# Two-layer trunk: retention with gated recurrence, sparse attention, gated feed-forward, RMS norms

A Trainium2 kernel in Tile, and a series of changes to it. Each change is traced through the code, then its result is given.

The residual for 256 tokens stays in SBUF as `xres`, with features on partitions and tokens along the free dimension. Weights stream in by DMA as a list of `Job` entries; ScalarE and VectorE split each weight piece and each projection input into a high and a low float32r part, and TensorE adds three of the four products in PSUM accumulators. Generators in `running` and `late` evacuate the accumulators and carry out norms, retention, recurrence, attention and gating between the matmul pieces, with buffers handed out from the `narrow` and `wide` slots and Tile generating the semaphores. The last down projection makes the activations the stationary operand, so its sums come out with tokens on partitions; `turn_residual` transposes `xres` into `xt` to match, and `add_tokens` adds, normalises and stores. Projection inputs are stored with even tokens before odd ones, and `both_moving` interleaves them again for the other projections.

## The inputs

The reference program's inputs, by name, type and shape:

~~~text
x: float32 [1, 256, 2048]
norm_mix: float32 [2, 2048]
norm_ffn: float32 [2, 2048]
e_w_in: float32 [1, 2048, 6144]
e_ret_gn: float32 [1, 1024]
e_conv_w: float32 [1, 4, 1024]
e_conv_b: float32 [1, 1024]
e_gate_a_w: float32 [1, 8, 128, 128]
e_gate_a_b: float32 [1, 1024]
e_gate_x_w: float32 [1, 8, 128, 128]
e_gate_x_b: float32 [1, 1024]
e_lambda: float32 [1, 1024]
e_w_out: float32 [1, 2048, 2048]
o_w_in: float32 [1, 2048, 4176]
o_w_out: float32 [1, 2048, 2048]
rel_bias: float32 [32, 16]
ffn_w_gu: float32 [2, 2048, 11264]
ffn_conv_w: float32 [2, 3, 5632]
ffn_conv_b: float32 [2, 5632]
ffn_w_down: float32 [2, 5632, 2048]
final_norm: float32 [2048]
~~~

## The kernel

This version passes the check below.

~~~python
import math
from collections import deque
from contextlib import ExitStack, contextmanager, nullcontext
import concourse.bass as bass
import concourse.tile as tile
from concourse import mybir
from concourse._compat import with_exitstack
F32 = mybir.dt.float32
F32R = mybir.dt.float32r
AF = mybir.ActivationFunctionType
ALU = mybir.AluOpType
AX = mybir.AxisListType
P = 128
T = 256
D = 2048
KT = D // P
DFF = 5632
FT = DFF // P
NQ = 4
QT = FT // NQ
RH = 8
RD = 128
NB = 8
AH = 16
KVH = 4
G = AH // KVH
IH = 16
ID = 64
TOPK = 64
BUCKETS = 32
MAXDIST = 128
EPS = 1e-6
NEG = -1e30
SCALE = RD ** -0.5
WSCALE = IH ** -0.5 * ID ** -0.5
GELU_C = 2.0 * math.sqrt(2.0 / math.pi)
OUT_LATE0 = (7, 15)
OUT_LATE1 = (14, 15)
GROUP = 4
LEAD = 4
WARM = 18
PMM = 5
DELAY = 2
LAST_MARK = 2 * LEAD + 1
NARROW = 24
WIDE = 8
PROJ0 = []
for _h in range(RH - 2):
    PROJ0 += [(_c, _h) for _c in "vqkrgy"]
PROJ0 += [(_c, _h) for _h in (RH - 2, RH - 1) for _c in "vqkr"]
PROJ0 += [(_c, _h) for _h in (RH - 2, RH - 1) for _c in "gy"]
PROJ0_COL = {"q": 0, "k": RH, "v": 2 * RH, "g": 3 * RH, "r": 4 * RH, "y": 4 * RH + NB}
PROJ1 = [("i", 0)] + [("a", j) for j in range(8)] + [("k", j) for j in range(KVH)] + \
        [("v", j) for j in range(KVH)] + [("q", j) for j in range(AH)]
PROJ1_COL = {"q": 0, "k": AH, "v": AH + KVH, "a": AH + 2 * KVH}
VEC = {}
_n = 0
for _name, _w in (("mix0", KT), ("ffn0", KT), ("mix1", KT), ("ffn1", KT), ("fin", KT), ("gn", RH),
                  ("cw", 4 * NB), ("cb", NB), ("ba", NB), ("bx", NB), ("lam", NB),
                  ("fw0", 3 * FT), ("fb0", FT), ("fw1", 3 * FT), ("fb1", FT)):
    VEC[_name] = (_n, _w)
    _n += _w
NVEC = _n
class Job:
    def __init__(self, src, mms, post=None, barrier=None, width=P, held=False):
        self.width = width
        self.held = held
        self.src = src
        self.mms = mms
        self.post = post
        self.barrier = barrier
@with_exitstack
def trunk_kernel(ctx: ExitStack, tc: tile.TileContext, a):
    nc = tc.nc
    keep = ctx.enter_context(tc.tile_pool(name="keep", bufs=1))
    wraw = ctx.enter_context(tc.tile_pool(name="wraw", bufs=4))
    whi = ctx.enter_context(tc.tile_pool(name="whi", bufs=4))
    wlo = ctx.enter_context(tc.tile_pool(name="wlo", bufs=4))
    small = ctx.enter_context(tc.tile_pool(name="small", bufs=3))
    pmm = ctx.enter_context(tc.tile_pool(name="pmm", bufs=PMM, space=bass.MemoryType.PSUM))
    pss = ctx.enter_context(tc.tile_pool(name="pss", bufs=8 - PMM, space=bass.MemoryType.PSUM))
    dram = ctx.enter_context(tc.tile_pool(name="dram", bufs=1, space=bass.MemoryType.DRAM))
    xres = keep.tile([P, KT, T], F32, name="xres")
    xs = keep.tile([P, KT, 2 * T], F32R, name="xs")
    act = [keep.tile([P, QT, 2 * T], F32R, name=f"act{i}") for i in range(2)]
    rs = keep.tile([P, T], F32, name="rs")
    rtok = keep.tile([P, 2], F32, name="rtok")
    ssq = keep.tile([P, T], F32, name="ssq")
    vec = keep.tile([P, NVEC], F32, name="vec")
    ident = keep.tile([P, P], F32, name="ident")
    ones = keep.tile([P, P], F32, name="ones")
    mhalf = keep.tile([P, 2], F32, name="mhalf")
    gpad = [keep.tile([P, T + 2], F32, name=f"gpad{i}") for i in range(2)]
    def mixsrc(k):
        return (act[0][:, k, :] if k < 8 else act[1][:, k - 8, :])
    def col(name, i):
        o, w = VEC[name]
        return vec[:, o + i:o + i + 1]
    narrow = keep.tile([P, NARROW, T], F32, name="narrow")
    wide = keep.tile([P, WIDE, 3 * P], F32, name="wide")
    squares = wide.rearrange("p n c -> p (n c)").rearrange("p (m t) -> p m t", t=T)
    slots = [narrow[:, i, :] for i in range(NARROW)]
    free = {T: deque(slots), 3 * P: deque(wide[:, i, :] for i in range(WIDE))}
    spare = deque(act[i][:, j, :] for i in range(2) for j in range(KT // 2, QT))
    def new(w=T):
        return free[w].popleft()
    def done(*tiles):
        for t in tiles:
            free[t.shape[-1]].append(t)
    def high(v):
        return v.rearrange("p (two c h) -> p two c h", two=2, c=2)[:, :, 0, :]
    def low(v):
        return v.rearrange("p (two c h) -> p two c h", two=2, c=2)[:, :, 1, :]
    def parity(v):
        return v.rearrange("p (h two) -> p two h", two=2)
    def both_moving(v):
        return v.rearrange("p (two c h) -> p c h two", two=2, c=2)
    def high_moving(v):
        return both_moving(v)[:, 0]
    def weights_moving(v):
        return v.rearrange("p (two n) -> p n two", two=2)
    def tokens(v, b, c):
        o = (2 * b + c) * P
        return v[:, o:o + P]
    def split(dst, src):
        nc.scalar.activation(high(dst), parity(src), AF.Copy)
        nc.vector.tensor_tensor(low(dst), parity(src), high(dst).bitcast(F32), op=ALU.subtract)
    def split_plain(dst, src):
        nc.scalar.activation(dst[:, 0:T], src, AF.Copy)
        nc.vector.tensor_tensor(dst[:, T:2 * T], src, dst[:, 0:T].bitcast(F32), op=ALU.subtract)
    def total(ps, out):
        t = new()
        with behind(LAST_MARK) if state["start"] else nullcontext():
            nc.scalar.activation(t, ps[:, T:2 * T], AF.Copy)
            nc.vector.tensor_tensor(out, ps[:, 0:T], t, op=ALU.add)
        done(t)
    state = {"rs": False, "turn": True, "start": True}
    running = []
    late = []
    cuts, marks = {}, {}
    @contextmanager
    def behind(piece=None):
        with ExitStack() as order:
            for ins in marks.get(piece, cuts).values():
                order.enter_context(tc.issue_after(ins))
            yield
    @contextmanager
    def in_order():
        with behind():
            traced = nc.cur_bb.bb.instructions
            n = len(traced)
            yield
        for ins in traced[n:]:
            if ins.engine in (nc.scalar.engine, nc.vector.engine):
                cuts[ins.engine] = ins
    def advance(queue):
        for g in list(queue):
            try:
                next(g)
            except StopIteration:
                queue.remove(g)
    def settle():
        while running:
            before = len(running)
            state["turn"] = True
            advance(running)
            if len(running) == before:
                advance(late)
    def norm_input(m, gname):
        x = xs[:, m, :]
        with in_order() if gname == "mix0" else nullcontext():
            nc.scalar.activation(high(x), parity(xres[:, m, :]), AF.Copy, scale=col(gname, m))
            nc.vector.scalar_tensor_tensor(low(x), parity(xres[:, m, :]), col(gname, m),
                                           high(x).bitcast(F32), op0=ALU.mult, op1=ALU.subtract)
    def norm_first():
        for m in range(0, KT, 4):
            yield
            if m == 0:
                yield
            o = 4 + m % 8 if m else 0
            with behind():
                nc.scalar.activation(squares[:, o:o + 4, :], xres[:, m:m + 4, :], AF.Square)
                if m:
                    nc.vector.tensor_tensor(squares[:, 0:4, :], squares[:, 0:4, :], squares[:, o:o + 4, :], op=ALU.add)
        yield
        with behind():
            nc.vector.tensor_tensor(squares[:, 0:2, :], squares[:, 0:2, :], squares[:, 2:4, :], op=ALU.add)
            nc.vector.tensor_tensor(ssq, squares[:, 0, :], squares[:, 1, :], op=ALU.add)
        yield
        yield
        yield from norm_scale(0, 2)
    def norm_square(m):
        s = ssq if m == 0 else new()
        nc.scalar.activation(s, xres[:, m, :], AF.Square)
        if m > 0:
            nc.gpsimd.tensor_tensor(ssq, ssq, s, op=ALU.add)
            done(s)
    ready = [0]
    def first_tiles(n):
        for m in range(ready[0], n):
            norm_input(m, "mix0")
        ready[0] = max(ready[0], n)
    def norm_scale(delay, pause=1):
        for _ in range(delay):
            yield
        ps = pss.tile([P, 2], F32, name="ps_n", tag="ps")
        for b in range(2):
            nc.tensor.matmul(ps[:, b:b + 1], lhsT=ssq[:, b * P:(b + 1) * P], rhs=ones[:, 0:1],
                             start=True, stop=True)
        ms = small.tile([P, 2], F32, name="ms")
        nc.vector.tensor_scalar(ms, ps, 1.0 / D, EPS, op0=ALU.mult, op1=ALU.add)
        nc.gpsimd.tensor_tensor(rtok, ms, mhalf, op=ALU.pow)
        dg = new()
        for b in range(2):
            nc.vector.tensor_scalar(dg[:, b * P:(b + 1) * P], ident, rtok[:, b:b + 1], None, op0=ALU.mult)
        for _ in range(pause):
            yield
        pb = pss.tile([P, T], F32, name="ps_b", tag="ps")
        nc.tensor.matmul(pb, lhsT=ones, rhs=dg, start=True, stop=True)
        nc.scalar.activation(rs, pb, AF.Copy)
        done(dg)
        state["rs"] = True
    def residual(m, ps, gname):
        nc.vector.tensor_tensor(xres[:, m, :], xres[:, m, :], ps[:, 0:T], op=ALU.add)
        nc.vector.tensor_tensor(xres[:, m, :], xres[:, m, :], ps[:, T:2 * T], op=ALU.add)
        if gname:
            norm_input(m, gname)
            norm_square(m)
            if m == KT - 1:
                state["rs"] = False
                late.append(norm_scale(DELAY))
        return
        yield
    jobs = []
    acc = {}
    def bank(key):
        if key not in acc:
            acc[key] = pmm.tile([P, 2 * T], F32, name="acc", tag="acc")
        return acc[key]
    def simple(src, key, rhs, n, post, barrier=None):
        jobs.append(Job(src, [(key, rhs(k), k == 0, k == n - 1) for k in range(n)], post, barrier))
    L0 = {}
    def rotate(dst, f):
        s = new()
        nc.scalar.activation(s[0:64], f[64:128], AF.Copy)
        nc.scalar.activation(s[64:128], f[0:64], AF.Copy)
        t = new()
        nc.vector.tensor_tensor(t, f, L0["cos"], op=ALU.mult)
        nc.gpsimd.tensor_tensor(s, s, L0["sin"], op=ALU.mult)
        nc.vector.tensor_tensor(dst, t, s, op=ALU.add)
        done(s, t)
    def fold_rotary():
        nc.vector.tensor_tensor(L0["cos"], L0["rot"][:, 0:T], rs, op=ALU.mult)
        nc.vector.tensor_tensor(L0["sin"], L0["rot"][:, T:2 * T], rs, op=ALU.mult)
    def wait_rs():
        while not (state["rs"] and state["turn"]):
            yield
        state["turn"] = False
    def to_tokens(f, out, scaled):
        pt = pss.tile([P, T], F32, name="ps_t", tag="ps")
        for b in range(2):
            nc.tensor.transpose(pt[:, b * P:(b + 1) * P], f[:, b * P:(b + 1) * P], ident)
        for b in range(2):
            nc.scalar.activation(out[:, b * P:(b + 1) * P], pt[:, b * P:(b + 1) * P], AF.Copy,
                                 scale=rtok[:, b:b + 1] if scaled else 1.0)
    def post_v0(h):
        def gen(ps):
            f = new()
            total(ps, f)
            yield from wait_rs()
            yield
            yield
            L0["v", h] = new()
            to_tokens(f, L0["v", h], True)
            done(f)
        return gen
    def post_q0(h):
        def gen(ps):
            f = new()
            total(ps, f)
            yield from wait_rs()
            if h == 0:
                fold_rotary()
            L0["q", h] = new()
            rotate(L0["q", h], f)
            done(f)
        return gen
    def post_k0(h):
        def gen(ps):
            f = new()
            total(ps, f)
            yield from wait_rs()
            kr = new()
            rotate(kr, f)
            done(f)
            dec = new(3 * P)
            nc.sync.dma_start(dec, a["decay"][h])
            yield
            yield
            yield
            q = L0.pop(("q", h))
            sp = pss.tile([P, 3 * P], F32, name="ps_s", tag="ps")
            nc.tensor.matmul(sp[:, 0:T], lhsT=kr[:, 0:P], rhs=q, start=True, stop=True)
            nc.tensor.matmul(sp[:, T:3 * P], lhsT=kr[:, P:T], rhs=q[:, P:T], start=True, stop=True)
            sc = new(3 * P)
            nc.vector.tensor_tensor(sc, sp, dec, op=ALU.mult)
            done(q, kr, dec)
            yield
            yield
            v = L0.pop(("v", h))
            yp = pss.tile([P, T], F32, name="ps_y", tag="ps")
            nc.tensor.matmul(yp[:, 0:P], lhsT=sc[:, 0:P], rhs=v[:, 0:P], start=True, stop=True)
            nc.tensor.matmul(yp[:, P:T], lhsT=sc[:, P:T], rhs=v[:, 0:P], start=True, stop=False)
            nc.tensor.matmul(yp[:, P:T], lhsT=sc[:, T:3 * P], rhs=v[:, P:T], start=False, stop=True)
            s2 = small.tile([P, 2], F32, name="s2")
            jk = new()
            for b in range(2):
                nc.scalar.activation(jk[:, b * P:(b + 1) * P], yp[:, b * P:(b + 1) * P], AF.Square,
                                     accum_out=s2[:, b:b + 1])
            r2 = small.tile([P, 2], F32, name="r2")
            nc.gpsimd.tensor_scalar(r2, s2, 1.0 / RD, EPS, op0=ALU.mult, op1=ALU.add)
            nc.gpsimd.tensor_tensor(r2, r2, mhalf, op=ALU.pow)
            done(sc, v, jk)
            yn = new()
            for b in range(2):
                nc.scalar.activation(yn[:, b * P:(b + 1) * P], yp[:, b * P:(b + 1) * P], AF.Copy,
                                     scale=r2[:, b:b + 1])
            yield
            yield
            pt = pss.tile([P, T], F32, name="ps_t", tag="ps")
            for b in range(2):
                nc.tensor.transpose(pt[:, b * P:(b + 1) * P], yn[:, b * P:(b + 1) * P], ident)
            done(yn)
            while ("g", h) not in L0:
                yield
            sg = L0.pop(("g", h))
            nc.vector.scalar_tensor_tensor(sg, pt, col("gn", h), sg, op0=ALU.mult, op1=ALU.mult)
            split(mixsrc(h), sg)
            done(sg)
        return gen
    def post_g0(h):
        def gen(ps):
            f = new()
            total(ps, f)
            yield from wait_rs()
            nc.vector.tensor_tensor(f, f, rs, op=ALU.mult)
            s = new()
            nc.scalar.activation(s, f, AF.Sigmoid)
            nc.gpsimd.tensor_tensor(s, s, f, op=ALU.mult)
            done(f)
            L0["g", h] = s
        return gen
    def post_r0(n):
        def gen(ps):
            pad = L0["pad"]
            f = new()
            total(ps, f)
            yield from wait_rs()
            nc.vector.tensor_tensor(pad[:, 3:3 + T], f, rs, op=ALU.mult)
            done(f)
            gw = new()
            nc.sync.dma_start(gw, a["gates"][n])
            xc = new()
            nc.scalar.activation(xc, pad[:, 3:3 + T], AF.Identity, bias=col("cb", n), scale=col("cw", 3 * NB + n))
            for j in range(3):
                nc.vector.scalar_tensor_tensor(xc, pad[:, j:j + T], col("cw", j * NB + n), xc,
                                               op0=ALU.mult, op1=ALU.add)
            yield
            yield
            yield
            gp = pss.tile([P, 2 * T], F32, name="ps_g", tag="ps")
            nc.tensor.matmul(gp[:, 0:T], lhsT=gw[:, 0:P], rhs=xc, start=True, stop=True)
            nc.tensor.matmul(gp[:, T:2 * T], lhsT=gw[:, P:T], rhs=xc, start=True, stop=True)
            while "sp4" not in L0:
                yield
            ga, gx, th = new(), new(), new()
            nc.scalar.activation(ga, gp[:, 0:T], AF.Sigmoid, bias=col("ba", n))
            nc.scalar.activation(gx, gp[:, T:2 * T], AF.Sigmoid, bias=col("bx", n))
            nc.scalar.activation(th, ga, AF.Tanh, scale=L0["sp4"][:, n:n + 1])
            nc.scalar.activation(ga, ga, AF.Exp, scale=L0["sp8"][:, n:n + 1])
            nc.scalar.activation(th, th, AF.Sqrt, scale=-1.0)
            nc.vector.tensor_tensor(gx, gx, xc, op=ALU.mult)
            nc.vector.scalar_tensor_tensor(th, ga, 1.0, th, op0=ALU.add, op1=ALU.mult)
            nc.vector.tensor_tensor(gx, gx, th, op=ALU.mult)
            nc.vector.tensor_tensor_scan(th, ga, gx, 0.0, op0=ALU.mult, op1=ALU.add)
            done(gw, xc, ga, gx)
            L0["h", n] = th
        return gen
    def post_y0(n):
        def gen(ps):
            f = new()
            total(ps, f)
            yield from wait_rs()
            nc.vector.tensor_tensor(f, f, rs, op=ALU.mult)
            c = new()
            nc.scalar.activation(c, f, AF.Square)
            nc.vector.tensor_scalar(c, c, 0.044715, 1.0, op0=ALU.mult, op1=ALU.add)
            nc.gpsimd.tensor_tensor(c, c, f, op=ALU.mult)
            yield
            nc.scalar.activation(c, c, AF.Sigmoid, scale=GELU_C)
            nc.gpsimd.tensor_tensor(f, c, f, op=ALU.mult)
            done(c)
            yield
            while ("h", n) not in L0:
                yield
            hh = L0.pop(("h", n))
            nc.vector.tensor_tensor(f, f, hh, op=ALU.mult)
            split(mixsrc(RH + n), f)
            done(f, hh)
        return gen
    post0 = {"v": post_v0, "q": post_q0, "k": post_k0, "g": post_g0, "r": post_r0, "y": post_y0}
    lead = [(("p0", i), xs[:, k, :], k == 0, k == KT - 1) for k in range(KT) for i in range(LEAD)]
    for j in range(LEAD):
        posts = [(("p0", i), post0[PROJ0[i][0]](PROJ0[i][1])) for i in range(LEAD)]
        jobs.append(Job(a["w0"][j], lead[KT * j:KT * (j + 1)], posts if j == LEAD - 1 else None))
    for i, (kind, h) in enumerate(PROJ0):
        if i < LEAD:
            continue
        simple(a["w0"][i], ("p0", i), lambda k: xs[:, k, :], KT, post0[kind](h))
    def out_proj(src, late, gname, tag):
        early = [k for k in range(KT) if k not in late]
        ne = len(early)
        def post(m):
            return lambda ps: residual(m, ps, gname)
        pos = [0]
        def block(n):
            o = pos[0]
            pos[0] += P * n * P
            return src[o:pos[0]].rearrange("(p c) -> p c", p=P)
        for m in range(GROUP):
            jobs.append(Job(block(ne), [((tag, m), mixsrc(k), i == 0, False) for i, k in enumerate(early)]))
        mms, posts = [], []
        for m in range(GROUP):
            mms += [((tag, m), mixsrc(k), False, k == late[-1]) for k in late]
            posts.append(((tag, m), post(m)))
        jobs.append(Job(block(len(mms)), mms, posts, barrier=True))
        for m in range(GROUP, KT):
            jobs.append(Job(block(KT), [((tag, m), mixsrc(k), k == 0, k == KT - 1) for k in range(KT)], post(m)))
    def ffn(l, gnext):
        hold = {}
        def post_gate(j):
            def gen(ps):
                g = gpad[j % 2]
                f = new()
                total(ps, f)
                yield from wait_rs()
                nc.vector.tensor_tensor(g[:, 2:2 + T], f, rs, op=ALU.mult)
                done(f)
                c = new()
                nc.scalar.activation(c, g[:, 2:2 + T], AF.Identity, bias=col(f"fb{l}", j), scale=col(f"fw{l}", 2 * FT + j))
                for t in (1, 0):
                    nc.vector.scalar_tensor_tensor(c, g[:, t:t + T], col(f"fw{l}", t * FT + j), c,
                                                   op0=ALU.mult, op1=ALU.add)
                nc.scalar.activation(c, c, AF.Silu)
                hold[j] = c
            return gen
        def post_up(j):
            def gen(ps):
                f = new()
                total(ps, f)
                yield from wait_rs()
                nc.vector.tensor_tensor(f, f, rs, op=ALU.mult)
                while j not in hold:
                    yield
                c = hold.pop(j)
                nc.vector.tensor_tensor(f, f, c, op=ALU.mult)
                split(act[(j // QT) % 2][:, j % QT, :], f)
                done(f, c)
            return gen
        def gu(q):
            for j in range(q * QT, (q + 1) * QT):
                first = q == 0 and j == 0
                simple(a[f"wgu{l}"][2 * j], (f"g{l}", j), lambda k: xs[:, k, :], KT, post_gate(j), barrier=first)
                simple(a[f"wgu{l}"][2 * j + 1], (f"u{l}", j), lambda k: xs[:, k, :], KT, post_up(j))
        def down(q):
            for m in range(KT):
                def post(ps, m=m):
                    return residual(m, ps, gnext if q == NQ - 1 else None)
                simple(a[f"wd{l}"][q, m], (f"d{l}", q, m), lambda k: act[q % 2][:, k, :], QT, post, barrier=m == 0)
        if gnext is None:
            down = down_tokens
        gu(0)
        gu(1)
        down(0)
        gu(2)
        down(1)
        gu(3)
        down(2)
        down(3)
    W4 = 4 * P
    NC = D // W4
    KEPT = 2
    xt = narrow[:, NARROW - KT:NARROW, :].rearrange("p (b m) t -> p b (m t)", b=2)
    fin = wide.rearrange("p n c -> p (n c)")[:, 0:D]
    final = {}
    def reserve_tokens():
        upper = slots[NARROW - KT:]
        keep_free = [t for t in free[T] if not any(t is u for u in upper)]
        assert len(keep_free) == len(free[T]) - KT and len(free[3 * P]) == WIDE
        free[T] = deque(keep_free)
        free[3 * P].clear()
    def turn_residual():
        nc.sync.dma_start(fin, a["fin"])
        for b in range(2):
            for c in range(NC):
                yield
                pt = pss.tile([P, W4], F32, name="ps_t", tag="ps")
                for i in range(4):
                    x = xres[:, 4 * c + i, :].rearrange("p (h two) -> p two h", two=2)[:, b]
                    nc.tensor.transpose(pt[:, i * P:(i + 1) * P], x, ident)
                nc.scalar.activation(xt[:, b, c * W4:(c + 1) * W4], pt, AF.Copy)
    def add_tokens(b, c, ps, last):
        x = xt[:, b, c * W4:(c + 1) * W4]
        nc.vector.tensor_tensor(x, x, ps, op=ALU.add)
        if last:
            if b not in final:
                final[b] = small.tile([P, NC], F32, name="fs")
            jk = narrow[:, 2 * b:2 * b + 2, :].rearrange("p m t -> p (m t)")
            nc.scalar.activation(jk, x, AF.Square, accum_out=final[b][:, c:c + 1])
            nc.vector.tensor_tensor(x, x, fin[:, c * W4:(c + 1) * W4], op=ALU.mult)
            if c == NC - 1:
                r = small.tile([P, 1], F32, name="fr")
                nc.vector.tensor_reduce(r, final[b], axis=AX.X, op=ALU.add)
                nc.vector.tensor_scalar(r, r, 1.0 / D, EPS, op0=ALU.mult, op1=ALU.add)
                nc.gpsimd.tensor_tensor(r, r, mhalf[:, 0:1], op=ALU.pow)
                for e in range(NC):
                    y = xt[:, b, e * W4:(e + 1) * W4]
                    if e % 2:
                        nc.scalar.activation(y, y, AF.Copy, scale=r)
                    else:
                        nc.vector.tensor_scalar(y, y, r, None, op0=ALU.mult)
                    nc.sync.dma_start(a["out"][:, b, e * W4:(e + 1) * W4], y)
        return
        yield
    def down_tokens(q):
        last = q == NQ - 1
        units = [(c, k) for c in range(NC) for k in range(QT - (KEPT if last else 0))]
        if last:
            units += [(c, k) for c in range(NC) for k in range(QT - KEPT, QT)]
        mms = [((q, c), act[q % 2][:, k, :], k == 0, k == QT - 1) for c, k in units]
        for i in range(0, len(units), 4):
            jobs.append(Job(a["wd1"][q, i // 4], mms[i:i + 4], None, barrier=i == 0, width=W4,
                            held=last and i >= len(units) - NC * KEPT))
    def token_products(b, job, lo, hi, h, l):
        for i in range(lo, hi):
            (q, c), x, start, stop = job.mms[i]
            if ("t", q, b, c) not in acc:
                pool = pss if q == NQ - 1 and b == 1 and c > 0 else pmm
                acc["t", q, b, c] = pool.tile([P, W4], F32, name="tok", tag="ps" if pool is pss else "acc")
            ps = acc["t", q, b, c]
            wh = weights_moving(h[:, (i - lo) * W4:(i - lo + 1) * W4])
            wl = weights_moving(l[:, (i - lo) * W4:(i - lo + 1) * W4])
            nc.tensor.matmul(ps, lhsT=tokens(x, b, 0), rhs=wh, start=start, stop=False)
            nc.tensor.matmul(ps, lhsT=tokens(x, b, 0), rhs=wl, start=False, stop=False)
            nc.tensor.matmul(ps, lhsT=tokens(x, b, 1), rhs=wh, start=False, stop=stop)
            if stop:
                running.append(add_tokens(b, c, acc.pop(("t", q, b, c)), q == NQ - 1))
    L1 = {}
    def post_i1(_):
        def gen(ps):
            f = new()
            total(ps, f)
            yield from wait_rs()
            ki = new()
            nc.vector.tensor_tensor(ki[64:128], f[64:128], rs[64:128], op=ALU.mult)
            nc.scalar.activation(ki[0:64], ki[64:128], AF.Copy)
            kk = spare.popleft()
            split_plain(kk, ki)
            done(ki)
            L1["ki"] = kk
            r2 = small.tile([P, 2], F32, name="rw")
            nc.vector.scalar_tensor_tensor(r2, rtok, WSCALE, rtok, op0=ALU.mult, op1=ALU.mult)
            rq = keep.tile([P, 2], F32, name="rq")
            nc.vector.tensor_scalar(rq, rtok, SCALE, None, op0=ALU.mult)
            L1["rq"] = rq
            yield
            pt = pss.tile([P, 2 * IH], F32, name="ps_t", tag="ps")
            wi = keep.tile([P, 2 * IH], F32, name="wit")
            for b in range(2):
                nc.tensor.transpose(pt[:, b * IH:(b + 1) * IH], f[0:IH, b * P:(b + 1) * P], ident[0:IH, 0:IH])
            for b in range(2):
                nc.scalar.activation(wi[:, b * IH:(b + 1) * IH], pt[:, b * IH:(b + 1) * IH], AF.Copy,
                                     scale=r2[:, b:b + 1])
            done(f)
            L1["wi"] = wi
        return gen
    def post_a1(j):
        def gen(ps):
            f = new()
            total(ps, f)
            qs = []
            for e in range(2):
                c = slice(e * T, e * T + T)
                if e == 0:
                    qs = spare.popleft()
                hi, lo = slice(64 * e, 64 * e + 64), slice(64 - 64 * e, 128 - 64 * e)
                nc.scalar.activation(qs[hi, c], f[hi], AF.Copy)
                nc.vector.tensor_tensor(qs[lo, c], f[hi], qs[hi, c].bitcast(F32), op=ALU.subtract)
            done(f)
            while "wi" not in L1:
                yield
            yield
            if j == 0:
                L1["score"] = new(3 * P)
            sc, ki, wi = L1["score"], L1["ki"], L1["wi"]
            for e in range(2):
                h = 2 * j + e
                sp = pss.tile([P, 3 * P], F32, name="ps_s", tag="ps")
                o = e * T
                nc.tensor.matmul(sp[:, 0:T], lhsT=qs[:, o + P:o + T], rhs=ki[:, 0:T], start=True, stop=False)
                nc.tensor.matmul(sp[:, 0:T], lhsT=qs[:, o + P:o + T], rhs=ki[:, T:2 * T], start=False, stop=True)
                nc.tensor.matmul(sp[:, T:3 * P], lhsT=qs[:, o:o + P], rhs=ki[:, 0:P], start=True, stop=False)
                nc.tensor.matmul(sp[:, T:3 * P], lhsT=qs[:, o:o + P], rhs=ki[:, T:T + P], start=False, stop=True)
                rl = new(3 * P)
                nc.scalar.activation(rl, sp, AF.Relu)
                for b, cols in ((1, slice(0, T)), (0, slice(T, 3 * P))):
                    w = wi[:, b * IH + h:b * IH + h + 1]
                    if h == 0:
                        nc.vector.tensor_scalar(sc[:, cols], rl[:, cols], w, None, op0=ALU.mult)
                    else:
                        nc.vector.scalar_tensor_tensor(sc[:, cols], rl[:, cols], w, sc[:, cols],
                                                       op0=ALU.mult, op1=ALU.add)
                done(rl)
                yield
            spare.append(qs)
            if j == 7:
                spare.append(ki)
                tri = L1["tri"]
                nc.vector.tensor_tensor(sc[:, P:T], sc[:, P:T], tri, op=ALU.add)
                nc.vector.tensor_tensor(sc[:, T:3 * P], sc[:, T:3 * P], tri, op=ALU.add)
                for cols in (slice(0, T), slice(T, 3 * P)):
                    for r in range(TOPK // 8):
                        m8 = small.tile([P, 8], F32, name="m8")
                        nc.vector.max(out=m8, in_=sc[:, cols])
                        nc.vector.match_replace(out=sc[:, cols], in_to_replace=m8, in_values=sc[:, cols], imm_value=-3e38)
                        if r % 2:
                            yield
                nc.vector.tensor_scalar(sc, sc, -2e38, NEG, op0=ALU.is_gt, op1=ALU.mult)
                nc.vector.tensor_tensor(sc[:, P:T], sc[:, P:T], tri, op=ALU.add)
                nc.vector.tensor_tensor(sc[:, T:3 * P], sc[:, T:3 * P], tri, op=ALU.add)
                L1["mask"] = sc
        return gen
    def post_k1(j):
        def gen(ps):
            f = new()
            total(ps, f)
            yield from wait_rs()
            nc.vector.tensor_tensor(f, f, rs, op=ALU.mult)
            L1["k", j] = f
        return gen
    def post_v1(j):
        def gen(ps):
            f = new()
            total(ps, f)
            yield
            vt = new()
            to_tokens(f, vt, True)
            done(f)
            L1["v", j] = vt
        return gen
    def post_q1(h):
        def gen(ps):
            f = new()
            total(ps, f)
            while "mask" not in L1:
                yield
            bm = new(3 * P)
            bias = L1.pop(("b", h))
            nc.gpsimd.tensor_tensor(bm[:, 0:T], bias, L1["mask"][:, 0:T], op=ALU.add)
            nc.gpsimd.tensor_tensor(bm[:, T:3 * P], bias[:, P:T], L1["mask"][:, T:3 * P], op=ALU.add)
            done(bias)
            yield
            k, v = L1["k", h // G], L1["v", h // G]
            sp = pss.tile([P, 3 * P], F32, name="ps_s", tag="ps")
            nc.tensor.matmul(sp[:, 0:T], lhsT=f[:, P:T], rhs=k, start=True, stop=True)
            nc.tensor.matmul(sp[:, T:3 * P], lhsT=f[:, 0:P], rhs=k[:, 0:P], start=True, stop=True)
            l = new(3 * P)
            mx = small.tile([P, 2], F32, name="mx")
            sm = small.tile([P, 2], F32, name="sm")
            for b, cols in ((1, slice(0, T)), (0, slice(T, 3 * P))):
                nc.vector.scalar_tensor_tensor(l[:, cols], sp[:, cols], L1["rq"][:, b:b + 1], bm[:, cols],
                                               op0=ALU.mult, op1=ALU.add)
                nc.vector.tensor_reduce(mx[:, b:b + 1], l[:, cols], axis=AX.X, op=ALU.max, negate=True)
                nc.scalar.activation(l[:, cols], l[:, cols], AF.Exp, bias=mx[:, b:b + 1], accum_out=sm[:, b:b + 1])
            done(f, bm)
            nc.vector.reciprocal(sm, sm)
            for b, cols in ((1, slice(0, T)), (0, slice(T, 3 * P))):
                nc.vector.tensor_scalar(l[:, cols], l[:, cols], sm[:, b:b + 1], None, op0=ALU.mult)
            yield
            yield
            pt = pss.tile([P, 3 * P], F32, name="ps_t", tag="ps")
            for s, d in ((2, 0), (0, 1), (1, 2)):
                nc.tensor.transpose(pt[:, d * P:(d + 1) * P], l[:, s * P:(s + 1) * P], ident)
            lt = l
            nc.scalar.activation(lt, pt, AF.Copy)
            yield
            op = pss.tile([P, T], F32, name="ps_o", tag="ps")
            nc.tensor.matmul(op, lhsT=v[:, 0:P], rhs=lt[:, 0:T], start=True, stop=False)
            nc.tensor.matmul(op[:, P:T], lhsT=v[:, P:T], rhs=lt[:, T:3 * P], start=False, stop=True)
            done(lt)
            if h == AH - 1:
                done(L1["mask"], *[L1[n, j] for n in "kv" for j in range(KVH)])
            split(mixsrc(h), op)
        return gen
    def prep_bias():
        rb = small.tile([BUCKETS, AH], F32, name="rb", bufs=1)
        oh = new(3 * P)
        nc.sync.dma_start(rb, a["rel"])
        nc.sync.dma_start(oh[0:BUCKETS], a["onehot"])
        rp = pss.tile([P, 3 * P], F32, name="ps_r", tag="ps")
        nc.tensor.matmul(rp[0:AH], lhsT=rb, rhs=oh[0:BUCKETS], start=True, stop=True)
        rt = new(3 * P)
        nc.vector.tensor_copy(rt[0:AH], rp[0:AH])
        scr = dram.tile([AH, P, 3 * P], F32, name="scr")
        L1["scr"] = scr
        L1["rt"] = rt
        done(oh)
        tri = keep.tile([P, P], F32, name="tri")
        nc.sync.dma_start(tri, a["tri"])
        L1["tri"] = tri
    def spread_bias(i):
        rows = slice(8 * i, 8 * i + 8)
        rt = L1["rt"]
        nc.sync.dma_start(L1["scr"][:, rows], rt[0:AH].unsqueeze(1).to_broadcast([AH, 8, 3 * P]))
        if i == AH - 1:
            done(rt)
    def load_bias(h):
        scr = L1["scr"]
        b = new()
        src = bass.AP(tensor=scr.tensor, offset=scr.offset + h * P * 3 * P + P - 1, ap=[[3 * P - 1, P], [1, T]])
        nc.sync.dma_start(b, src)
        L1["b", h] = b
    post1 = {"i": post_i1, "a": post_a1, "k": post_k1, "v": post_v1, "q": post_q1}
    out_proj(a["w0o"], OUT_LATE0, "ffn0", "o0")
    ffn(0, "mix1")
    mid = len(jobs)
    for i, (kind, h) in enumerate(PROJ1):
        simple(a["w1"][i], ("p1", i), lambda k: xs[:, k, :], KT, post1[kind](h), barrier=i == 0)
    q_start = mid + len(PROJ1) - AH
    out_proj(a["w1o"], OUT_LATE1, "ffn1", "o1")
    turn_at = len(jobs) + 4
    ffn(1, None)
    pieces = []
    for ji, job in enumerate(jobs):
        n = len(job.mms)
        cut = (n + 1) // 2
        pieces += [(ji, 0, cut), (ji, cut, n)]
    raws, splits = {}, {}
    def load(ji):
        if ji >= len(jobs) or ji in raws:
            return
        n = len(jobs[ji].mms)
        w = wraw.tile([P, KT * P], F32, name="raw", tag="raw")
        if ji >= LEAD:
            nc.sync.dma_start(w[:, 0:n * jobs[ji].width], jobs[ji].src)
        raws[ji] = w
    def cutw(pi):
        if pi >= len(pieces) or pi in splits:
            return
        ji, lo, hi = pieces[pi]
        width = jobs[ji].width
        w = raws[ji][:, lo * width:hi * width]
        h = whi.tile([P, KT // 2 * P], F32R, name="wh", tag="wh")
        l = wlo.tile([P, KT // 2 * P], F32R, name="wl", tag="wl")
        n = (hi - lo) * width
        splits[pi] = (h, l)
        ends = list(range(4 * P, n + 1, 4 * P)) if ji < LEAD else [n]
        if pi == 0:
            ends.insert(0, 2 * P)
        c = 0
        for e in ends:
            if ji < LEAD:
                first_tiles((ji * KT + lo + e // P - 1) // LEAD + 1)
            with in_order() if pi < 2 * LEAD + 8 else nullcontext():
                nc.scalar.activation(h[:, c:e], w[:, c:e], AF.Copy)
                nc.vector.tensor_tensor(l[:, c:e], w[:, c:e], h[:, c:e].bitcast(F32), op=ALU.subtract)
            c = e
        marks[pi] = dict(cuts)
    nc.vector.memset(ones, 1.0)
    idle = keep.tile([P, T], mybir.dt.bfloat16, name="idle")
    nc.vector.memset(idle, 0.0)
    warm = pss.tile([P, T], F32, name="ps_w", tag="ps")
    for _ in range(WARM):
        nc.tensor.matmul(warm, lhsT=idle[:, 0:P], rhs=idle, start=True, stop=True)
    tiny = small.tile([P, 1], F32, name="tiny")
    nc.scalar.activation(tiny, ones[:, 0:1], AF.Exp)
    nc.scalar.dma_start(vec[:, 0:KT], a["vec"][:, 0:KT])
    load(0)
    nc.scalar.dma_start(raws[0][:, 0:2 * P], jobs[0].src[:, 0:2 * P])
    xn = 0
    for c in range(4 * LEAD):
        j, o = divmod(c, 4)
        load(j)
        while xn < KT and xn * LEAD < 4 * (c + 1):
            n = 1 if xn < 2 else 2
            nc.sync.dma_start(xres[:, xn:xn + n, :], a["x"][:, xn:xn + n, :])
            xn += n
        at = 2 * P if c == 0 else 4 * P * o
        nc.sync.dma_start(raws[j][:, at:4 * P * (o + 1)], jobs[j].src[:, at:4 * P * (o + 1)])
    nc.vector.memset(mhalf, -0.5)
    for g in gpad:
        nc.gpsimd.memset(g[:, 0:2], 0.0)
    rot = keep.tile([P, 2 * T], F32, name="rot")
    L0["rot"] = rot
    L0["cos"] = keep.tile([P, T], F32, name="cosr")
    L0["sin"] = keep.tile([P, T], F32, name="sinr")
    L0["pad"] = keep.tile([P, T + 3], F32, name="rpad")
    nc.gpsimd.memset(L0["pad"][:, 0:3], 0.0)
    terms = (17, 15, 13, 11, 9, 7, 5, 3, 1)
    nt = len(terms)
    series = keep.tile([P, NB, nt], F32, name="series")
    power = keep.tile([P, NB, nt], F32, name="power")
    for i, c in enumerate(terms):
        nc.gpsimd.memset(series[:, :, i:i + 1], 1.0 / c)
    nc.gpsimd.memset(power[:, :, 0:1], 0.0)
    def softplus_scales():
        lam = vec[:, VEC["lam"][0]:VEC["lam"][0] + NB]
        ab = small.tile([P, NB], F32, name="sp_a", bufs=1)
        e = small.tile([P, NB], F32, name="sp_e", bufs=1)
        z = small.tile([P, NB], F32, name="sp_z", bufs=1)
        m = small.tile([P, NB], F32, name="sp_m", bufs=1)
        sp4 = keep.tile([P, NB], F32, name="sp4")
        sp8 = keep.tile([P, NB], F32, name="sp8")
        with behind():
            nc.vector.tensor_scalar(ab, lam, -1.0, None, op0=ALU.mult)
            nc.vector.tensor_scalar(m, lam, -1.0, 0.0, op0=ALU.mult, op1=ALU.max)
        nc.vector.tensor_tensor(ab, ab, lam, op=ALU.min)
        nc.scalar.activation(e, ab, AF.Exp)
        yield
        nc.vector.tensor_scalar(z, e, 2.0, None, op0=ALU.add)
        nc.vector.reciprocal(z, z)
        nc.vector.tensor_tensor(z, e, z, op=ALU.mult)
        zb = z.unsqueeze(2).to_broadcast([P, NB, nt - 1])
        nc.vector.tensor_tensor(power[:, :, 1:nt], zb, zb, op=ALU.mult)
        flat = series.rearrange("p n t -> p (n t)")
        nc.vector.tensor_tensor_scan(flat, power.rearrange("p n t -> p (n t)"), flat, 0.0, op0=ALU.mult, op1=ALU.add)
        nc.vector.tensor_tensor(z, z, series[:, :, nt - 1], op=ALU.mult)
        nc.vector.scalar_tensor_tensor(m, z, 2.0, m, op0=ALU.mult, op1=ALU.add)
        nc.vector.tensor_scalar(sp4, m, -4.0, None, op0=ALU.mult)
        nc.vector.tensor_scalar(sp8, m, -8.0, None, op0=ALU.mult)
        L0["sp4"], L0["sp8"] = sp4, sp8
    for pi in range(4):
        cutw(pi)
    AHEAD = 3
    kept = []
    for pi, (ji, lo, hi) in enumerate(pieces):
        job = jobs[ji]
        if lo == 0:
            load(max(ji + 3, LEAD))
            if ji == 2:
                nc.sync.dma_start(vec[:, KT:NVEC], a["vec"][:, KT:NVEC])
                nc.sync.dma_start(ident, a["ident"])
                nc.sync.dma_start(rot, a["rot"])
            if ji == LEAD - 1:
                late.append(norm_first())
            if ji == LEAD + 1:
                late.append(softplus_scales())
            if ji == len(PROJ0) + 4:
                prep_bias()
            if ji == turn_at:
                late.append(turn_residual())
            if 0 <= ji - len(PROJ0) - 24 < AH:
                spread_bias(ji - len(PROJ0) - 24)
            if q_start - 4 <= ji - 2 < q_start - 4 + AH:
                load_bias(ji - 2 - (q_start - 4))
        for d in range(1, AHEAD + 1):
            if pi + d < len(pieces) and pieces[pi + d][0] <= ji + 2:
                cutw(pi + d)
        if lo == 0 and job.barrier:
            settle()
        if lo == 0 and ji == turn_at - 4:
            reserve_tokens()
        h, l = splits.pop(pi)
        if job.width > P:
            for b in range(1 if job.held else 2):
                token_products(b, job, lo, hi, h, l)
            if job.held:
                kept.append((job, lo, hi, h, l))
        for i in range(lo, hi if job.width == P else lo):
            key, rhs, start, stop = job.mms[i]
            ps = bank(key)
            c = slice((i - lo) * P, (i - lo + 1) * P)
            nc.tensor.matmul(ps, lhsT=h[:, c], rhs=both_moving(rhs), start=start, stop=False)
            nc.tensor.matmul(ps[:, T:2 * T], lhsT=l[:, c], rhs=high_moving(rhs), start=False, stop=stop)
        state["start"] = ji < LEAD + 1
        advance(late)
        state["turn"] = True
        advance(running)
        if hi == len(job.mms) and job.post:
            posts = job.post if isinstance(job.post, list) else [(job.mms[0][0], job.post)]
            for key, p in posts:
                running.append(p(acc.pop(key)))
    for piece in kept:
        token_products(1, *piece)
        advance(running)
    settle()
def _host_constants():
    import numpy as np
    f = np.float32
    half = RD // 2
    freqs = (f(10000.0) ** (-np.arange(half, dtype=f) / f(half))).astype(f)
    ang = (np.arange(T, dtype=f)[None, :] * freqs[:, None]).astype(f)
    cos, sin = np.cos(ang).astype(f), np.sin(ang).astype(f)
    rot = np.concatenate([np.concatenate([cos, cos], 0), np.concatenate([-sin, sin], 0)], 1)
    logg = np.log1p(-np.exp2(-5.0 - np.arange(RH, dtype=np.float64)))
    diff = np.arange(T)[None, :] - np.arange(P)[:, None]
    dec = np.where(diff[None] >= 0, np.exp(np.maximum(diff, 0)[None] * logg[:, None, None]) * SCALE, 0.0)
    decay = np.concatenate([dec, dec[:, :, :P]], 2)
    u = np.arange(3 * P)
    n = np.maximum(2 * P - 1 - u, 0)
    exact = BUCKETS // 2
    nf = np.maximum(n, exact).astype(f)
    large = exact + (np.log(nf / f(exact)).astype(f) / f(math.log(MAXDIST / exact)) * f(BUCKETS - exact)).astype(np.int32)
    bucket = np.where(n < exact, n, np.minimum(large, BUCKETS - 1))
    onehot = (bucket[None, :] == np.arange(BUCKETS)[:, None])
    tri = np.where(np.arange(P)[None, :] <= np.arange(P)[:, None], 0.0, NEG)
    return {"rot": rot.astype(f), "decay": decay.astype(f), "onehot": onehot.astype(f),
            "tri": tri.astype(f), "ident": np.eye(P, dtype=f)}
def _tiles(w, cols):
    import numpy as np
    k = w.shape[0] // P
    t = w.reshape(k, P, w.shape[1] // P, P).transpose(2, 1, 0, 3)
    return np.ascontiguousarray(t[cols]).reshape(len(cols), P, k * P)
def _grouped(w, late):
    import numpy as np
    k = w.shape[0] // P
    t = w.reshape(k, P, w.shape[1] // P, P).transpose(1, 2, 0, 3)
    early = [i for i in range(k) if i not in late]
    parts = [t[:, m, early] for m in range(GROUP)]
    parts.append(np.concatenate([t[:, m, list(late)] for m in range(GROUP)], 1))
    parts += [t[:, m] for m in range(GROUP, t.shape[1])]
    return np.concatenate([np.ascontiguousarray(z).reshape(-1) for z in parts])
def _by_tokens(w):
    import numpy as np
    t = w.reshape(NQ, QT, P, D // (4 * P), 2 * P, 2).transpose(0, 3, 1, 2, 5, 4)
    t = t.reshape(NQ, D // (4 * P), QT, P, 4 * P)
    out = []
    for q in range(NQ):
        if q < NQ - 1:
            units = t[q].reshape(-1, P, 4 * P)
        else:
            units = np.concatenate([t[q, :, :QT - 2].reshape(-1, P, 4 * P), t[q, :, QT - 2:].reshape(-1, P, 4 * P)], 0)
        out.append(units.reshape(QT, 4, P, 4 * P).transpose(0, 2, 1, 3).reshape(QT, P, KT * P))
    return np.stack(out)
def kernel(**inputs):
    import numpy as np
    import concourse.bacc as bacc
    from concourse.bass_utils import run_bass_kernel_spmd
    v = {n: np.asarray(z) for n, z in inputs.items()}
    arrays = {}
    arrays["x"] = v["x"].reshape(T, KT, P).transpose(2, 1, 0)
    arrays["w0"] = _tiles(v["e_w_in"][0], [PROJ0_COL[k] + i for k, i in PROJ0])
    w0 = arrays["w0"]
    lead = w0[:LEAD].reshape(LEAD, P, KT, P).transpose(2, 0, 1, 3).reshape(LEAD, KT, P, P)
    w0[:LEAD] = lead.transpose(0, 2, 1, 3).reshape(LEAD, P, D)
    arrays["w0o"] = _grouped(v["e_w_out"][0], OUT_LATE0)
    w1 = v["o_w_in"][0]
    edge = (AH + 2 * KVH + 8) * P
    z = np.zeros((D, 48), w1.dtype)
    w1 = np.concatenate([w1[:, :edge], w1[:, edge + ID:], z, w1[:, edge:edge + ID]], 1)
    arrays["w1"] = _tiles(w1, [PROJ1_COL[k] + i if k != "i" else AH + 2 * KVH + 8 for k, i in PROJ1])
    arrays["w1o"] = _grouped(v["o_w_out"][0], OUT_LATE1)
    for l in range(2):
        order = [c for j in range(FT) for c in (j, FT + j)]
        arrays[f"wgu{l}"] = _tiles(v["ffn_w_gu"][l], order)
    wd = v["ffn_w_down"][0].reshape(NQ, QT, P, KT, P).transpose(0, 3, 2, 1, 4)
    arrays["wd0"] = wd.reshape(NQ, KT, P, QT * P)
    arrays["wd1"] = _by_tokens(v["ffn_w_down"][1])
    arrays["fin"] = np.broadcast_to(v["final_norm"].reshape(1, D), (P, D))
    rows = [v["norm_mix"][0], v["norm_ffn"][0], v["norm_mix"][1], v["norm_ffn"][1], v["final_norm"],
            v["e_ret_gn"][0], v["e_conv_w"][0], v["e_conv_b"][0], v["e_gate_a_b"][0], v["e_gate_x_b"][0], v["e_lambda"][0],
            v["ffn_conv_w"][0], v["ffn_conv_b"][0], v["ffn_conv_w"][1], v["ffn_conv_b"][1]]
    arrays["vec"] = np.concatenate([r.reshape(-1, P) for r in rows], 0).T
    arrays["gates"] = np.concatenate([v["e_gate_a_w"][0], v["e_gate_x_w"][0]], 2)
    arrays["rel"] = v["rel_bias"]
    arrays.update(_host_constants())
    arrays = {n: np.ascontiguousarray(z) for n, z in arrays.items()}
    nc = bacc.Bacc("TRN2", target_bir_lowering=False, num_devices=1)
    aps = {n: nc.dram_tensor(n, z.shape, mybir.dt.from_np(z.dtype), kind="ExternalInput").ap() for n, z in arrays.items()}
    aps["out"] = nc.dram_tensor("out", (P, 2, D), F32, kind="ExternalOutput").ap()
    with tile.TileContext(nc) as tc:
        trunk_kernel(tc, aps)
    r = run_bass_kernel_spmd(nc, [arrays], core_ids=[0])
    got = r.results[0]["out"]
    return np.ascontiguousarray(got).reshape(1, T, D)
~~~

## The check

Each version is built for the chip and then run in the instruction-level simulator with its race detector on. The run must end, and the outputs must be finite and agree with the reference within bounds. A version can fail by a data race (a PSUM bank conflict among them), a semaphore race, a deadlock, NaN or inf, wrong values, a read of memory that it has not written, or a refusal by the build. The simulator fills memory that was never written with NaN and refuses most reads of bytes that still belong to an earlier tile. Tile gives a tile its slot at its first write; tiles of one tag take their slots in the order in which the code first writes them, while other ready work may be reordered; a deadlock over slots is found when the kernel is built.

## Change 1, to the kernel above

~~~diff
--- before.py
+++ after.py
@@ -982,4 +982,4 @@
         trunk_kernel(tc, aps)
     r = run_bass_kernel_spmd(nc, [arrays], core_ids=[0])
     got = r.results[0]["out"]
-    return np.ascontiguousarray(got).reshape(1, T, D)
+    return np.ascontiguousarray(got.transpose(1, 0, 2)).reshape(1, T, D)
~~~

The host now transposes the first two axes of `got` before reshaping it to `(1, T, D)`, while everything that runs on the chip stays as printed. Two things are to be checked: whether `got[p, b]` holds token `b * P + p`, as the transposed reshape takes it to, and whether the products picked by `tokens` and the residual in `xt[:, b]` follow that same numbering.

The store `nc.sync.dma_start(a["out"][:, b, e * W4:(e + 1) * W4], y)` sends row `p` of `xt[:, b]` to `got[p, b]`. `turn_residual` fills that row from `xres[:, 4 * c + i, :].rearrange("p (h two) -> p two h", two=2)[:, b]`, whose column `h` is token 2h + b. So `got[p, b]` holds token 2p + b, while the transposed reshape puts it in row 128b + p.

`split` writes `high(dst)` from `parity(src)`, so token 2h + two lies in column 256·two + h of `act`. `tokens(x, b, 0)` takes the 128 columns from 256b, which are tokens 2h + b. They are the `lhsT`, and the Trainium skill's page "TensorE: Matmul & The Clock Gate" gives a matmul as `lhsT.T @ rhs`, so row `h` of the product is token 2h + b.

Products and residual thus agree with each other on 2p + b, not on 128b + p. The two numberings meet only at p = 0, b = 0 and at p = 127, b = 1. Row 1 receives token 2, and 254 of the 256 rows carry another token's values.

Verdict: it gives wrong values.

Result: the version gave wrong values.

~~~text
output 0 (1, 256, 2048): relative error 1.407e+00 (under 2e-2 is asked for); farthest at (0, 138, 1251): 76.68244171142578 for -82.66210174560547
~~~

## Change 2, to the kernel above

~~~diff
--- before.py
+++ after.py
@@ -506,7 +506,7 @@
                 yield
                 pt = pss.tile([P, W4], F32, name="ps_t", tag="ps")
                 for i in range(4):
-                    x = xres[:, 4 * c + i, :].rearrange("p (h two) -> p two h", two=2)[:, b]
+                    x = xres[:, 4 * c + i, b * P:(b + 1) * P]
                     nc.tensor.transpose(pt[:, i * P:(i + 1) * P], x, ident)
                 nc.scalar.activation(xt[:, b, c * W4:(c + 1) * W4], pt, AF.Copy)
     def add_tokens(b, c, ps, last):
~~~

`turn_residual` now transposes the contiguous columns `b * P` to `(b + 1) * P` of `xres` into `xt[:, b]`, instead of every second column. Two things are to be checked: whether each row of `xt[:, b]` and the product that `add_tokens` adds to it belong to the same token, and whether the rows stored to `out` have the order that the host's reshape expects.

In `post_up`, `split` writes `act` through `high(dst)` from `parity(src)`, which puts token 2h + two in column 256·two + h. `tokens(x, b, 0)` and `tokens(x, b, 1)` read the 256 columns from 256b, so row `h` of each product in `token_products` is token 2h + b. The changed line hands the transpose columns 128b to 128b + 127 of `xres`, which is in natural token order, so row `p` of `xt[:, b]` is token 128b + p. `nc.vector.tensor_tensor(x, x, ps, op=ALU.add)` then adds the two by row. At b = 0, p = 1 it adds the product of token 2 to the residual of token 1; the tokens agree only at (p, b) = (0, 0) and (127, 1).

The stores send row `p` of `xt[:, b]` to `out[p, b]`, and `reshape(1, T, D)` makes that row 2p + b. This order suits the products but not the residuals. The sum of squares in `final[b]` is also taken over the mixed row, so 254 of 256 output rows are wrong.

Verdict: it gives wrong values.

Result: the version gave wrong values.

~~~text
output 0 (1, 256, 2048): relative error 1.011e+00 (under 2e-2 is asked for); farthest at (0, 177, 202): -40.79286193847656 for 69.95645141601562
~~~

## Change 3, to the kernel above

~~~diff
--- before.py
+++ after.py
@@ -111,28 +111,30 @@
         return v.rearrange("p (two c h) -> p two c h", two=2, c=2)[:, :, 0, :]
     def low(v):
         return v.rearrange("p (two c h) -> p two c h", two=2, c=2)[:, :, 1, :]
-    def parity(v):
-        return v.rearrange("p (h two) -> p two h", two=2)
+    def halves(v):
+        return v.rearrange("p (two h) -> p two h", two=2)
     def both_moving(v):
         return v.rearrange("p (two c h) -> p c h two", two=2, c=2)
     def high_moving(v):
         return both_moving(v)[:, 0]
+    def sums(ps, c):
+        return ps[:, c * T:(c + 1) * T].rearrange("p (h two) -> p two h", two=2)
     def weights_moving(v):
         return v.rearrange("p (two n) -> p n two", two=2)
     def tokens(v, b, c):
         o = (2 * b + c) * P
         return v[:, o:o + P]
     def split(dst, src):
-        nc.scalar.activation(high(dst), parity(src), AF.Copy)
-        nc.vector.tensor_tensor(low(dst), parity(src), high(dst).bitcast(F32), op=ALU.subtract)
+        nc.scalar.activation(high(dst), halves(src), AF.Copy)
+        nc.vector.tensor_tensor(low(dst), halves(src), high(dst).bitcast(F32), op=ALU.subtract)
     def split_plain(dst, src):
         nc.scalar.activation(dst[:, 0:T], src, AF.Copy)
         nc.vector.tensor_tensor(dst[:, T:2 * T], src, dst[:, 0:T].bitcast(F32), op=ALU.subtract)
     def total(ps, out):
         t = new()
         with behind(LAST_MARK) if state["start"] else nullcontext():
-            nc.scalar.activation(t, ps[:, T:2 * T], AF.Copy)
-            nc.vector.tensor_tensor(out, ps[:, 0:T], t, op=ALU.add)
+            nc.scalar.activation(halves(t), sums(ps, 1), AF.Copy)
+            nc.vector.tensor_tensor(halves(out), sums(ps, 0), halves(t), op=ALU.add)
         done(t)
     state = {"rs": False, "turn": True, "start": True}
     running = []
@@ -169,8 +171,8 @@
     def norm_input(m, gname):
         x = xs[:, m, :]
         with in_order() if gname == "mix0" else nullcontext():
-            nc.scalar.activation(high(x), parity(xres[:, m, :]), AF.Copy, scale=col(gname, m))
-            nc.vector.scalar_tensor_tensor(low(x), parity(xres[:, m, :]), col(gname, m),
+            nc.scalar.activation(high(x), halves(xres[:, m, :]), AF.Copy, scale=col(gname, m))
+            nc.vector.scalar_tensor_tensor(low(x), halves(xres[:, m, :]), col(gname, m),
                                            high(x).bitcast(F32), op0=ALU.mult, op1=ALU.subtract)
     def norm_first():
         for m in range(0, KT, 4):
@@ -221,8 +223,8 @@
         done(dg)
         state["rs"] = True
     def residual(m, ps, gname):
-        nc.vector.tensor_tensor(xres[:, m, :], xres[:, m, :], ps[:, 0:T], op=ALU.add)
-        nc.vector.tensor_tensor(xres[:, m, :], xres[:, m, :], ps[:, T:2 * T], op=ALU.add)
+        for c in range(2):
+            nc.vector.tensor_tensor(halves(xres[:, m, :]), halves(xres[:, m, :]), sums(ps, c), op=ALU.add)
         if gname:
             norm_input(m, gname)
             norm_square(m)
@@ -506,7 +508,7 @@
                 yield
                 pt = pss.tile([P, W4], F32, name="ps_t", tag="ps")
                 for i in range(4):
-                    x = xres[:, 4 * c + i, :].rearrange("p (h two) -> p two h", two=2)[:, b]
+                    x = xres[:, 4 * c + i, b * P:(b + 1) * P]
                     nc.tensor.transpose(pt[:, i * P:(i + 1) * P], x, ident)
                 nc.scalar.activation(xt[:, b, c * W4:(c + 1) * W4], pt, AF.Copy)
     def add_tokens(b, c, ps, last):
@@ -982,4 +984,4 @@
         trunk_kernel(tc, aps)
     r = run_bass_kernel_spmd(nc, [arrays], core_ids=[0])
     got = r.results[0]["out"]
-    return np.ascontiguousarray(got).reshape(1, T, D)
+    return np.ascontiguousarray(got.transpose(1, 0, 2)).reshape(1, T, D)
~~~

Operands are split by token halves instead of parity, `total` and `residual` read PSUM through the strided `sums` view, and `turn_residual` and the host take contiguous halves. Two things are to be checked: whether `sums` undoes the column order that `both_moving` gives every accumulator read there, and whether `tokens`, `xt[:, b]` and the transposed `got` name the same tokens by `b`.

With `halves`, token 128·two + h goes to column 256·two + h of `xs` or `act`. `both_moving` streams in the order c, h, two, so accumulator column 256c + 2h + two holds that token. `sums(ps, c)` reads column 2h + two of half `c` as element (two, h), and `halves` names element (two, h) of its target as column 128·two + h. `total` writes `halves(t)` and `halves(out)`, and `residual` writes `halves(xres[:, m, :])`, so `f` and `xres` are in natural order. Every accumulator made by `bank` is read by one of these two. Each VectorE add has one input in PSUM, which is what the Trainium skill's page "PSUM — Partial Sum Buffer" allows.

`tokens(x, b, c)` takes 128 columns from 256b + 128c, which are tokens 128b + h, so product row `h` is token 128b + h. `turn_residual` transposes columns 128b to 128b + 127 of `xres`, and row `p` of `xt[:, b]` is token 128b + p. `out[p, b]` holds that token, and `got.transpose(1, 0, 2)` puts it in row 128b + p.

Verdict: it passes the check.

Result: the version passed the check.

## Change 4, on top of change 3

~~~diff
--- before.py
+++ after.py
@@ -508,7 +508,7 @@
                 yield
                 pt = pss.tile([P, W4], F32, name="ps_t", tag="ps")
                 for i in range(4):
-                    x = xres[:, 4 * c + i, b * P:(b + 1) * P]
+                    x = xres[:, 4 * c + i, :].rearrange("p (h two) -> p two h", two=2)[:, b]
                     nc.tensor.transpose(pt[:, i * P:(i + 1) * P], x, ident)
                 nc.scalar.activation(xt[:, b, c * W4:(c + 1) * W4], pt, AF.Copy)
     def add_tokens(b, c, ps, last):
~~~

`turn_residual` goes back to transposing every second column of `xres` into `xt[:, b]`, while the split by `halves`, the `sums` reads and the host's transpose stay. Two things are to be checked: whether each row of `xt[:, b]` belongs to the token whose product `add_tokens` adds there, and whether the rows of `out` have the order that the transposed reshape expects.

`split` writes `high(dst)` from `halves(src)`, so `act` keeps token 128·two + h in column 256·two + h. `tokens(x, b, 0)` starts at column 256b and `tokens(x, b, 1)` at 256b + 128; both hold tokens 128b + h, and row `h` of the product is token 128b + h. `residual` writes `halves(xres[:, m, :])` from `sums(ps, c)`, which leaves `xres` in natural order. The changed view `xres[:, 4 * c + i, :].rearrange("p (h two) -> p two h", two=2)[:, b]` has token 2h + b in column `h`, so row `p` of `xt[:, b]` is token 2p + b. At b = 0, p = 3, `add_tokens` adds the product of token 3 to the residual of token 6. Only (p, b) = (0, 0) and (127, 1) match.

`out[p, b]` receives row `p` of `xt[:, b]`, and `got.transpose(1, 0, 2)` places it in row 128b + p. That order fits the products and not the residuals. The squares behind `final[b]` come from the same mixed rows, so 254 of 256 output rows are wrong.

Verdict: it gives wrong values.

Result: the version gave wrong values.

~~~text
output 0 (1, 256, 2048): relative error 1.011e+00 (under 2e-2 is asked for); farthest at (0, 5, 939): 39.065773010253906 for -75.75887298583984
~~~
